# A change to a kernel

A Trainium2 kernel in raw Bass. Each change is traced through the code before it is run; then its result is given, and at the end why.

## The inputs

From the reference program:

~~~python
D_MODEL = 1024
BATCH = 1
SEQ = 256
DEPTH = 2
CHUNK = 64
EPS = 1e-6
N_BRANCHES = 2
D_CONV = D_MODEL
CONV_KERNEL = 31
D_POOL = D_MODEL
POOL_WINDOWS = (2, 4, 8, 16)
N_POOL_GROUPS = len(POOL_WINDOWS)
POOL_GROUP = D_POOL // N_POOL_GROUPS
D_IN = 2 * D_CONV + D_POOL + N_BRANCHES * D_MODEL
N_MOD = 6
PEER_HEADS = 8
PEER_NKEYS = 128
PEER_EXPERTS = PEER_NKEYS * PEER_NKEYS
PEER_DKEY = 256
PEER_DHALF = PEER_DKEY // 2
PEER_TOPK = 16
PEER_BLOCK = 128
kernel_name = "hybrid_gated_conv_pool_peer_encoder"
_drawn_inputs = setup_inputs
def setup_inputs(seed: int = 0) -> dict:
    key = jax.random.key(seed)
    ks = jax.random.split(key, 24)
    f32 = jnp.float32
    L, D = DEPTH, D_MODEL
    nrm = lambda k, shape, s: jax.random.normal(k, shape, f32) * s
    return {
        "x": nrm(ks[0], (BATCH, SEQ, D), 1.0),
        "c": nrm(ks[1], (BATCH, D), 1.0),
        "ada_w": nrm(ks[2], (L, D, N_MOD * D), 0.5 * D ** -0.5),
        "ada_b": nrm(ks[3], (L, N_MOD * D), 0.02),
        "norm1_g": 1.0 + nrm(ks[4], (L, D), 0.05),
        "w_in": nrm(ks[5], (L, D, D_IN), D ** -0.5),
        "b_in": nrm(ks[6], (L, D_IN), 0.02),
        "conv_w": nrm(ks[7], (L, CONV_KERNEL, D_CONV), CONV_KERNEL ** -0.5),
        "conv_b": nrm(ks[8], (L, D_CONV), 0.02),
        "conv_ln_g": 1.0 + nrm(ks[9], (L, D_CONV), 0.05),
        "conv_ln_b": nrm(ks[10], (L, D_CONV), 0.02),
        "w_conv_out": nrm(ks[11], (L, D_CONV, D), D_CONV ** -0.5),
        "pool_w": nrm(ks[12], (L, N_POOL_GROUPS, POOL_GROUP, POOL_GROUP), POOL_GROUP ** -0.5),
        "pool_scale": 0.5 + nrm(ks[13], (L, D_POOL), 0.1),
        "w_out": nrm(ks[14], (L, D, D), D ** -0.5),
        "b_out": nrm(ks[15], (L, D), 0.02),
        "norm2_g": 1.0 + nrm(ks[16], (L, D), 0.05),
        "peer_wq": nrm(ks[17], (L, D, PEER_HEADS * PEER_DKEY), D ** -0.5),
        "peer_keys": nrm(ks[18], (L, PEER_HEADS, 2, PEER_NKEYS, PEER_DHALF), PEER_DHALF ** -0.5),
        "peer_u": nrm(ks[19], (L, PEER_EXPERTS, D), D ** -0.5),
        "peer_v": nrm(ks[20], (L, PEER_EXPERTS, D), 1.0),
        "final_g": 1.0 + nrm(ks[21], (D,), 0.05),
    }
def setup_inputs(seed=0):
    import zlib
    import numpy as np
    out = dict(_drawn_inputs(seed))
    spreads = {}
    factors = {'b_in': 3.423, 'conv_b': 2.781, 'conv_ln_b': 3.377}
    for name, (base, spread) in spreads.items():
        noise = np.random.default_rng([zlib.crc32(name.encode()), seed]).standard_normal(out[name].shape)
        drawn = base * np.exp(spread * noise) if base else spread * noise
        out[name] = __import__('jax').numpy.asarray(drawn.astype(out[name].dtype))
    for name, factor in factors.items():
        out[name] = (out[name] * factor).astype(out[name].dtype)
    return out
~~~

## The kernel

This version passes the check below. Parts that the changes do not touch are left out, as marked.

~~~python
import numpy as np
import concourse.bass as bass
from concourse import mybir
from concourse.alu_op_type import AluOpType as ALU
from contextlib import ExitStack
F32 = mybir.dt.float32
F32R = mybir.dt.float32r
U32 = mybir.dt.uint32
ACT = mybir.ActivationFunctionType
AX = mybir.AxisListType
P = 128
D = 1024
T = 256
DEPTH = 2
KD = D // P
KP = 3
KV = KD - KP
TT = T // P
TAPS = 31
PADC = TAPS - 1
WINDOWS = (2, 4, 8, 16)
PADP = 16
HEADS = 8
HP = 2 * HEADS
NKEYS = 128
TOPK = 16
CHUNKS = NKEYS
EPS = 1e-6
NEG = -3.0e38
SLOTS = 4
SLOT = 2048
SEC = 1024
NB = SEC // SLOTS
CPS = 2
CSEC = SLOTS * CPS
USECS = CHUNKS // CSEC
N_ADA, N_IN = 6, 5
S_ADA01 = 0
S_X = 2
S_CO = 10
S_OUT = 11
S_Y = 12
S_Q1 = 14
S_U = 15
S_V = S_U + USECS
N_SEC = S_V + USECS
W_IN, W_CO, W_OUT, W_Q, N_W = 0, 16, 24, 32, 48
X_SECTIONS = ((("in", 0), ("in", 1), ("ada", 8), ("ada", 9)),
# ... lines 49 to 55 left out
X_PLACE = {block: (S_X + i, s) for i, slots in enumerate(X_SECTIONS) for s, block in enumerate(slots)}
def place(n):
    if n < W_CO:
        return X_PLACE["in", n // 2]
    if n < W_Q:
        return (S_CO if n < W_OUT else S_OUT), n % 8 // 2
    if n < W_Q + KD:
        return S_Y + (n - W_Q) // 4, n % 4 // 2
    return S_Q1, n % 8 // 2
V_N1, V_BIN, V_CB, V_LG, V_LB, V_PS, V_BO, V_N2 = 0, 8, 48, 56, 64, 72, 80, 88
ROWS_A = 96
V_ADAB, V_C, V_FG = ROWS_A, ROWS_A + 48, ROWS_A + 56
ROWS_B = 64
NVEC = ROWS_A + ROWS_B
M_SH1, M_SC1, M_G1, M_SH2, M_SC2, M_G2 = (KD * i for i in range(6))
TG = 4
NTG = T // TG
TB = 4
def build(nc, x, c, ada_w, ada_b, norm1_g, w_in, b_in, conv_w, conv_b, conv_ln_g, conv_ln_b, w_conv_out,
          pool_w, pool_scale, w_out, b_out, norm2_g, peer_wq, peer_keys, peer_u, peer_v, final_g, out):
    ctx = ExitStack()
    with ctx:
        def sb(name, shape, dt=F32, stack=ctx):
            return stack.enter_context(nc.sbuf_tensor(name, shape, dt))
        def sem(name):
            return ctx.enter_context(nc.semaphore(name))
        ring = sb("ring", [P, SLOTS, SLOT])
        x_t = sb("x_t", [P, KD, T])
        ident = sb("ident", [P, P])
        mean_w = sb("mean_w", [P, P])
        iota = sb("iota", [P, P])
        vecs = sb("vecs", [P, DEPTH * NVEC])
        lv = sb("lv", [P, NVEC])
        st_hi = sb("st_hi", [P, 2, D], F32R)
        st_lo = sb("st_lo", [P, 2, D], F32R)
        c_act = sb("c_act", [P, KD])
        mod = sb("mod", [P, 6 * KD])
        amp = sb("amp", [P, 2, KD])
        g1b = sb("g1b", [P, KD])
        inv_n = sb("inv_n", [P, PADP])
        eps = sb("eps", [P, 1])
        ones = sb("ones", [P, 1])
        own = sb("own", [P, 2, TB * TG])
        own_p = sb("own_p", [P, 2, TB * TG])
        ps = ctx.enter_context(nc.psum_tensor("ps", [P, 8, 512], F32))
        def tile(j):
            return ps[:, j % 4, 0:T]
        def co_tile(j):
            return ps[:, 4 + j % 2, 0:T]
        def pair(j):
            return ps[:, j // 2, (j % 2) * T:(j % 2 + 1) * T]
        def weight_tile(s, j):
            return ring[:, s, :].rearrange("p (k n) -> p k n", k=KD)[:, :, (j % 2) * P:(j % 2 + 1) * P]
        def by_group(v):
            return v.rearrange("p (k n) -> p k n", k=KD)
        mix = ExitStack()
        gates_q = sb("gates_q", [P, HP, T], stack=mix)
        keys_t = sb("keys_t", [P, HP, P], stack=mix)
        h = sb("h", [P, KD, T], stack=mix)
        sq = sb("sq", [P, KD, T], stack=mix)
# ... lines 116 to 119 left out
        y_parts = ExitStack()
        y_hi = sb("y_hi", [P, KD, T], F32R, stack=y_parts)
        y_lo = sb("y_lo", [P, KD, T], F32R, stack=y_parts)
        y_parts.close()
        win_a = sb("win_a", [P, KD, PADP + T], stack=mix)
# ... lines 125 to 141 left out
        idx_t = sb("idx_t", [P, 3, T])
        part = ExitStack()
        h_hi = sb("h_hi", [P, KD, T], F32R, stack=part)
        h_lo = sb("h_lo", [P, KD, T], F32R, stack=part)
        part.close()
        hot1 = sb("hot1", [P, 2, TG, P])
# ... lines 148 to 152 left out
        def tail(at, n, dt=F32):
            v = gs[:, R0 + at:R0 + at + n]
            return v if dt is F32 else v.bitcast(dt)
# ... lines 156 to 191 left out
        h_hi_ready = sem("h_hi_ready")
# ... lines 193 to 203 left out
        x_hi_ready = sem("x_hi_ready")
        y_out = sem("y_out")
# ... lines 206 to 212 left out
        x_lo_ready = sem("x_lo_ready")
        z_out = sem("z_out")
        conv_ready = sem("conv_ready")
        cen_mm = sem("cen_mm")
# ... lines 217 to 221 left out
        y_ready = sem("y_ready")
        res_ready = sem("res_ready")
        q_out = sem("q_out")
        score_mm = sem("score_mm")
        score_a = sem("score_a")
        score_v = sem("score_v")
        ut_mm = sem("ut_mm")
        ut_hi = sem("ut_hi")
        ut_lo = sem("ut_lo")
        s_mm = sem("s_mm")
        s_act = sem("s_act")
        logits_ready = sem("logits_ready")
        expo_ready = sem("expo_ready")
        picks_ready = sem("picks_ready")
        picks_mm = sem("picks_mm")
        idx_ready = sem("idx_ready")
        hot1_ready = sem("hot1_ready")
        hot1_last = sem("hot1_last")
        away_ready = sem("away_ready")
        hot2_ready = sem("hot2_ready")
        w_mm = sem("w_mm")
        w_used = sem("w_used")
        v_hi_ready = sem("v_hi_ready")
        v_lo_ready = sem("v_lo_ready")
        pv_mm = sem("pv_mm")
        o_a = sem("o_a")
        o_v = sem("o_v")
        o_mm = sem("o_mm")
        fin_ready = sem("fin_ready")
        def kview(w):
            return w.rearrange("l (k p) n -> l p k n", p=P)
        ada_v, in_v, co_v, wo_v, wq_v = (kview(w) for w in (ada_w, w_in, w_conv_out, w_out, peer_wq))
        u_v, v_v = (w.rearrange("l (c p) d -> l p c d", p=P) for w in (peer_u, peer_v))
# ... lines 255 to 257 left out
        def slot_done(eng, s, l, section, i=0):
            eng.wait_ge(slot_read[s], (l * N_SEC + i) + (section + 2))
        passed = sem("passed")
        def wait_alone(eng, semaphore, value):
            eng.wait_ge(semaphore, value)
            eng.sem_inc(passed, 1)
# ... lines 264 to 268 left out
            def load(l, first, i, s, dst, src):
                sp.wait_ge(slot_read[s], (l * N_SEC + i) + (first + 1))
                sp.dma_start(dst, src).then_inc(ring_full[s], 16)
            def stream(l, first, count, source):
                with sp.Fori(0, count) as i:
                    for s in range(SLOTS):
                        load(l, first, i, s, *source(i, s))
            def columns(l, w):
                return lambda i, s: (ring[:, s, :].rearrange("p (k n) -> p k n", k=KD),
                                     w[l, :, :, bass.ds(i * SEC + s * NB, NB)])
            def experts(l, w):
                return lambda i, s: (ring[:, s, :].rearrange("p (c d) -> p c d", c=CPS),
                                     w[l, :, bass.ds(i * CSEC + s * CPS, CPS), :])
            with sp.Fori(0, DEPTH) as l:
                def mixed(first, count, w, sixth):
                    with sp.Fori(0, count) as i:
                        for s in range(SLOTS):
                            src, at = (w, 0) if s < 2 else (ada_v, sixth * SEC)
                            load(l, first, i, s, ring[:, s, :].rearrange("p (k n) -> p k n", k=KD),
                                 src[l, :, :, bass.ds(i * (2 * NB) + (at + s % 2 * NB), NB)])
                def plain(first, w, section):
                    for s in range(SLOTS):
                        load(l, first, 0, s, *columns(l, w)(section, s))
# ... lines 292 to 307 left out
        def _(pool):
# ... lines 309 to 319 left out
            with pool.Fori(0, DEPTH) as l:
# ... lines 321 to 323 left out
                pool.tensor_tensor(xn[:, :, :], x_t[:, :, :], rs[:, :].unsqueeze(1).broadcast_to([P, KD, T]),
                                   ALU.mult).then_inc(xn_ready, 1)
                wait_alone(pool, tap_ready, l * TAPS + 1)
                for tap in range(1, TAPS):
# ... lines 328 to 330 left out
                    pool.drain()
                wait_alone(pool, z_out, l * (N_IN * KD) + (4 + 3 * KD))
                pool.drain()
                def window(dst, src, g, lo, shift):
                    k = 2 * g
                    end = PADP + T
                    pool.tensor_tensor(dst[:, k:KD, lo:end], src[:, k:KD, lo:end],
                                       src[:, k:KD, lo - shift:end - shift], ALU.add)
                    pool.drain()
# ... lines 340 to 343 left out
                for g, w in enumerate(WINDOWS):
                    v = (win_a, win_b)[g % 2][:, 2 * g:2 * g + 2, PADP:PADP + T]
                    pool.tensor_scalar(v[:, :, w - 1:T], v[:, :, w - 1:T], 1.0 / w, None, ALU.mult)
                    pool.tensor_tensor(v[:, :, 0:w - 1], v[:, :, 0:w - 1],
                                       inv_n[:, 0:w - 1].unsqueeze(1).broadcast_to([P, 2, w - 1]), ALU.mult)
                pool.drain()
                for g, w in enumerate(WINDOWS):
# ... lines 351 to 354 left out
                for j in range(1, KD):
                    pool.wait_ge(sq2_ready, l * KD + (j + 1))
                    last = pool.tensor_tensor(sq[:, 0, :], sq[:, 0, :], sq[:, j, :], ALU.add)
                    if j < KD - 1:
                        pool.drain()
                last.then_inc(sum_ready, 1)
                pool.wait_ge(idx_ready, l + 1)
                wait_alone(pool, s_mm, l * CHUNKS + (CHUNKS + 2))
                def away_rows(i, n):
                    pool.wait_ge(hot2_ready, (l * NTG + i * TB) + (n + 1))
                    pool.tensor_tensor(
                        away[:, n % 2, :, :], iota[:, :].unsqueeze(1).broadcast_to([P, TG, P]),
                        idx_t[:, 2, bass.ds(i * (TB * TG) + n * TG, TG)].unsqueeze(2).broadcast_to([P, TG, P]),
                        ALU.subtract).then_inc(away_ready, 1)
                def weight_turn(i, last=False):
                    pool.drain()
                    pool.tensor_copy(own_p[:, :, :], idx_t[:, 0:2, bass.ds(i * (TB * TG), TB * TG)])
                    pool.drain()
                    for n in range(TB):
                        if not (last and n == TB - 1):
                            away_rows(i, n + 1)
                        wait_alone(pool, w_mm, (l * NTG + i * TB) + (n + 1))
                        t = n * TG + TG - 1
                        pool.tensor_scalar(hot1[:, n % 2, TG - 1, :], iota[:, :], own_p[:, 0, t:t + 1],
                                           own_p[:, 1, t:t + 1], ALU.is_equal, ALU.mult).then_inc(hot1_last, 1)
                away_rows(0, 0)
                with pool.Fori(0, NTG // TB - 1) as i:
                    weight_turn(i)
                weight_turn(NTG // TB - 1, last=True)
        @block.scalar
        def _(act):
            for l in range(DEPTH):
                at = 0
                for w, n in ((norm1_g, 8), (b_in, 40), (conv_b, 8), (conv_ln_g, 8), (conv_ln_b, 8),
                             (pool_scale, 8), (b_out, 8), (norm2_g, 8)):
                    act.dma_start(rows[at:at + n, 2 * l, :], w[l].rearrange("(r p) -> r p", p=P)).then_inc(rows_in, 16)
                    at += n
                act.dma_start(rows[0:48, 2 * l + 1, :], ada_b[l].rearrange("(r p) -> r p", p=P)).then_inc(rows_in, 16)
                act.dma_start(rows[48:56, 2 * l + 1, :], c[0].rearrange("(r p) -> r p", p=P)).then_inc(rows_in, 16)
                act.dma_start(rows[56:64, 2 * l + 1, :], final_g.rearrange("(r p) -> r p", p=P)).then_inc(rows_in, 16)
            act.sem_inc(z_out, 4)
            act.sem_inc(hot2_ready, 2)
            act.sem_inc(s_act, 2)
# ... lines 398 to 400 left out
            def norm_root(l, n, per):
                act.activation(sq[:, :, :], x_t[:, :, :], ACT.Square).then_inc(sq_ready, 1)
                act.wait_ge(mean_mm, l * per + n)
                act.activation(root[:, :], ps[:, 6, 0:T], ACT.Sqrt, bias=eps[:, 0:1]).then_inc(root_ready, 1)
# ... lines 405 to 417 left out
            def square(l, j):
                act.wait_ge(x_sum, l * KD + (j + 1))
                act.activation(sq[:, j, :], x_t[:, j, :], ACT.Square).then_inc(sq2_ready, 1)
            def round_w(l, n):
                section, s = place(n)
                if n % 2 == 0:
                    act.wait_ge(ring_full[s], l * (N_SEC * 16) + (section + 1) * 16)
                act.wait_ge(part_mm, l * N_W + (n + 1))
                act.activation(by_group(st_hi[:, n % 2, :]), weight_tile(s, n), ACT.Copy).then_inc(w_hi, 1)
            with act.Fori(0, DEPTH) as l:
# ... lines 428 to 437 left out
                for k in range(KD):
                    act.activation(h_hi[:, k, :], xn[:, k, :], ACT.Identity, bias=mod[:, M_SH1 + k:M_SH1 + k + 1],
                                   scale=amp[:, 0, k:k + 1]).then_inc(h_hi_ready, 1)
                round_w(l, 0)
                act.wait_ge(h_ready, l * KD + KD)
                for i, (dst, func) in enumerate(((val_y, ACT.Identity), (sq, ACT.Sigmoid), (p_pad, ACT.Identity),
                                                 (gate_a, ACT.Sigmoid), (gate_b, ACT.Sigmoid))):
                    for j in range(KD):
# ... lines 446 to 454 left out
                        act.activation(o, tile(j), func,
                                       bias=lv[:, V_BIN + n:V_BIN + n + 1]).then_inc(z_out, 1)
                        if n >= W_CO:
                            for tap in (2 * (n - W_CO), 2 * (n - W_CO) + 1):
# ... lines 459 to 472 left out
                for j in range(KD):
                    if j + 1 < KD:
                        round_w(l, W_OUT + j + 1)
                    act.wait_ge(part_mm, l * N_W + (W_OUT + j + 3))
                    act.activation(scaled[:, j, :], tile(j), ACT.Identity, bias=g1b[:, j:j + 1],
                                   scale=mod[:, M_G1 + j:M_G1 + j + 1]).then_inc(res_ready, 1)
                    if j:
                        square(l, j - 1)
# ... lines 481 to 483 left out
                for k in range(KD):
                    act.wait_ge(scaled_ready, l * (2 * KD) + (KD + k + 1))
                    act.activation(h_hi[:, k, :], scaled[:, k, :], ACT.Identity,
                                   bias=mod[:, M_SH2 + k:M_SH2 + k + 1]).then_inc(h_hi_ready, 1)
                round_w(l, W_Q)
                for j in range(HP):
                    if j + 1 < HP:
                        round_w(l, W_Q + j + 1)
                    act.wait_ge(part_mm, l * N_W + (W_Q + j + 3))
                    act.activation(q_t[:, j, :], tile(j), ACT.Copy).then_inc(q_out, 1)
                act.wait_ge(score_mm, l * TT + 2)
                act.activation(scores[:, HP * P:2 * HP * P].rearrange("p (b n) -> p b n", n=512),
                               ps[:, 4:8, :], ACT.Copy).then_inc(score_a, 1)
                def round_u(sec, n):
                    sec, n = sec + n // CSEC, n % CSEC
                    cc, b = sec * CSEC + n, n % 2
                    if b == 0:
                        act.wait_ge(ut_mm, (l * (CHUNKS // 2) + sec * (CSEC // 2)) + (n // 2 + 1))
                    else:
                        slot_done(act, n // CPS, l, S_U, sec)
                    act.wait_ge(s_mm, (l * CHUNKS + cc) + 1)
                    act.activation(st_hi[:, b, :].rearrange("p (a n) -> p a n", a=2),
                                   ps[:, 2 * b:2 * b + 2, :], ACT.Copy).then_inc(ut_hi, 1)
                def gelu(cc, b):
                    act.wait_ge(s_mm, (l * CHUNKS + cc) + 3)
                    act.activation(gs[:, bass.ds(cc * T, T)], ps[:, 4 + b, 0:T], ACT.Gelu).then_inc(s_act, 1)
                def u_section(i, last=False):
                    for n in range(CSEC):
                        if not (last and n == CSEC - 1):
                            round_u(i, n + 1)
                        gelu(i * CSEC + n, n % 2)
# ... lines 515 to 522 left out
                with act.Fori(0, NTG // TB) as i:
                    for n in range(TB):
                        b = n % 2
                        act.wait_ge(away_ready, (l * NTG + i * TB) + (n + 1))
                        act.activation(away[:, b, :, :], away[:, b, :, :], ACT.Abs)
                        act.drain()
                        act.wait_ge(w_mm, (l * NTG + i * TB) + (n + 1))
                        act.activation(hot2[:, b, :, :], away[:, b, :, :], ACT.Relu, bias=1.0,
                                       scale=-1.0).then_inc(hot2_ready, 1)
                act.wait_ge(w_used, l * NTG + (NTG + 2))
                with act.Fori(0, USECS) as i:
                    for n in range(CSEC):
# ... lines 535 to 548 left out
        def _(dve):
# ... lines 550 to 558 left out
            def norm_scale(l, n, gain):
                dve.wait_ge(root_ready, n)
                dve.reciprocal(rs[:, :], root[:, :])
                dve.drain()
                for k in range(KD):
                    dve.scalar_tensor_tensor(scaled[:, k, :], x_t[:, k, :], gain(k), rs[:, :], ALU.mult,
                                             ALU.mult).then_inc(scaled_ready, 1)
            wait_alone(dve, c_ready, 1)
            with dve.Fori(0, DEPTH) as l:
# ... lines 568 to 585 left out
                def ada_half(a, q):
                    acc = ada_acc5 if a == 5 else ada_acc[:, a % 2, :]
                    return acc[:, q * 2 * NB:(q + 1) * 2 * NB]
                def ada_between(n, at, section, s, dst):
                    if at <= n < at + 4:
                        ada_steps(section, s, dst, (2 * (n - at), 2 * (n - at) + 1))
                def rest_w(n):
                    section, s = place(n)
                    dve.wait_ge(w_hi, l * N_W + (n + 1))
                    dve.tensor_tensor(by_group(st_lo[:, n % 2, :]), weight_tile(s, n),
                                      by_group(st_hi[:, n % 2, :]).bitcast(F32),
                                      ALU.subtract).then_inc(slot_read[s] if n % 2 else w_lo, 1)
                def take_mod(a0, a1):
                    dve.wait_ge(ada_mm, l * (2 * N_ADA) + 2 * a1)
                    dve.tensor_tensor(mod[:, a0 * KD:a1 * KD], ps[:, 7, a0 * KD:a1 * KD],
                                      lv[:, V_ADAB + a0 * KD:V_ADAB + a1 * KD], ALU.add)
                    dve.drain()
# ... lines 603 to 612 left out
                dve.scalar_tensor_tensor(amp[:, 0, :], mod[:, M_SC1:M_SC1 + KD], 1.0, lv[:, V_N1:V_N1 + KD], ALU.add,
                                         ALU.mult).then_inc(mod_ready, 1)
                dve.drain()
                dve.wait_ge(xn_ready, l + 1)
                for k in range(KD):
                    dve.tensor_scalar(h[:, k, :], xn[:, k, :], amp[:, 0, k:k + 1],
                                      mod[:, M_SH1 + k:M_SH1 + k + 1], ALU.mult, ALU.add).then_inc(h_ready, 1)
                dve.drain()
                for k in range(KD):
                    dve.wait_ge(h_hi_ready, l * (2 * KD) + (k + 1))
                    last = dve.tensor_tensor(h_lo[:, k, :], h[:, k, :], h_hi[:, k, :].bitcast(F32), ALU.subtract)
                last.then_inc(x_lo_ready, 1)
# ... lines 625 to 628 left out
                for j in range(KD):
                    dve.wait_ge(z_out, l * (N_IN * KD) + (4 + KD + j + 1))
                    dve.tensor_tensor(u_pad[:, j, PADC:PADC + T], val_y[:, j, :], sq[:, j, :], ALU.mult).then_inc(glu_ready, 1)
                dve.drain()
                for k in range(KV):
# ... lines 634 to 647 left out
                for k in range(KV):
                    dve.scalar_tensor_tensor(conv[:, k, :], u_pad[:, k, TAPS - 1:TAPS - 1 + T],
                                             cw[:, (TAPS - 1) * KD + k:(TAPS - 1) * KD + k + 1], conv[:, k, :],
                                             ALU.mult, ALU.add).then_inc(conv_ready, 1)
                dve.wait_ge(cen_mm, l + 1)
                for k in range(KD):
# ... lines 654 to 657 left out
                for k in range(KD):
                    dve.tensor_tensor(scaled[:, k, :], conv[:, k, :], rs[:, :], ALU.mult).then_inc(scaled_ready, 1)
                rest_w(W_CO)
                for k in range(KD):
                    dve.wait_ge(conv_act, l * KD + (k + 1))
                    dve.tensor_copy(h_hi[:, k, :], conv[:, k, :]).then_inc(x_hi_ready, 1)
                dve.drain()
                dve.tensor_tensor(h_lo[:, :, :], conv[:, :, :], h_hi[:, :, :].bitcast(F32), ALU.subtract).then_inc(x_lo_ready, 1)
                for j in range(KD):
                    if j % 2 == 0:
                        dve.wait_ge(pool_mm, l * (KD // 2) + (j // 2 + 1))
                    dve.scalar_tensor_tensor(pool_out[:, j, :], pair(j),
                                             lv[:, V_PS + j:V_PS + j + 1], gate_b[:, j, :], ALU.mult,
                                             ALU.mult).then_inc(pool_ready, 1)
                for j in range(KD):
                    if j + 1 < KD:
                        rest_w(W_CO + j + 1)
                    dve.wait_ge(part_mm, l * N_W + (W_CO + j + 3))
                    dve.tensor_tensor(val_y[:, j, :], co_tile(j), gate_a[:, j, :], ALU.mult).then_inc(y_out, 1)
                    dve.drain()
                    dve.tensor_tensor(val_y[:, j, :], val_y[:, j, :], pool_out[:, j, :], ALU.add)
                    dve.drain()
                    dve.tensor_copy(y_hi[:, j, :], val_y[:, j, :]).then_inc(x_hi_ready, 1)
                    dve.drain()
                    last = dve.tensor_tensor(y_lo[:, j, :], val_y[:, j, :], y_hi[:, j, :].bitcast(F32), ALU.subtract)
# ... lines 683 to 686 left out
                dve.scalar_tensor_tensor(amp[:, 1, :], mod[:, M_SC2:M_SC2 + KD], 1.0, lv[:, V_N2:V_N2 + KD],
                                         ALU.add, ALU.mult).then_inc(mod_ready, 1)
                for j in range(KD):
                    if j + 1 < KD:
                        rest_w(W_OUT + j + 1)
                    dve.wait_ge(res_ready, l * KD + (j + 1))
                    dve.tensor_tensor(x_t[:, j, :], x_t[:, j, :], scaled[:, j, :], ALU.add).then_inc(x_sum, 1)
                norm_scale(l, l * 3 + 3, lambda k: amp[:, 1, k:k + 1])
                for k in range(KD):
                    dve.wait_ge(h_hi_ready, l * (2 * KD) + (KD + k + 1))
                    last = dve.scalar_tensor_tensor(h_lo[:, k, :], scaled[:, k, :], mod[:, M_SH2 + k:M_SH2 + k + 1],
                                                    h_hi[:, k, :].bitcast(F32), ALU.add, ALU.subtract)
# ... lines 699 to 705 left out
                dve.wait_ge(score_mm, l * TT + 1)
                dve.tensor_copy(scores[:, 0:HP * P].rearrange("p (b n) -> p b n", n=512), ps[:, 0:4, :]).then_inc(score_v, 1)
                wait_alone(dve, score_a, l + 1)
                def rest_u(cc, b):
                    dve.wait_ge(ut_hi, (l * CHUNKS + cc) + 3)
                    dve.tensor_tensor(st_lo[:, b, :].rearrange("p (a n) -> p a n", a=2), ps[:, 2 * b:2 * b + 2, :],
                                      st_hi[:, b, :].bitcast(F32).rearrange("p (a n) -> p a n", a=2),
                                      ALU.subtract).then_inc(ut_lo, 1)
                def top16(values, spare, n_idx):
                    dve.max(best_v[:, 0:8], values)
                    dve.drain()
                    dve.match_replace(out=spare, in_to_replace=best_v[:, 0:8], in_values=values, imm_value=NEG)
                    dve.max_index(n_idx[:, 0:8], best_v[:, 0:8], values)
                    dve.drain()
                    dve.max(best_v[:, 8:16], spare)
                    dve.drain()
                    dve.max_index(n_idx[:, 8:16], best_v[:, 8:16], spare)
                    dve.drain()
# ... lines 724 to 763 left out
                dve.tensor_tensor(shifted.rearrange("p (g k) -> p g k", **by_head),
                                  logits.rearrange("p (g k) -> p g k", **by_head),
                                  logits.rearrange("p (g k) -> p g k", **by_head)[:, :, 0:1].broadcast_to(
                                      [P, TT * HEADS, TOPK]), ALU.subtract).then_inc(logits_ready, 1)
                with dve.Fori(0, CSEC // 2) as i:
# ... lines 769 to 775 left out
                dve.tensor_tensor(picks[:, T:2 * T].rearrange("p (g k) -> p g k", **by_head),
                                  expo.rearrange("p (g k) -> p g k", **by_head),
                                  total_r.unsqueeze(2).broadcast_to([P, TT * HEADS, TOPK]), ALU.mult).then_inc(picks_ready, 1)
                with dve.Fori(0, CSEC // 2) as i:
                    for n in range(2):
                        rest_u(i * 2 + (11 * CSEC + n), n)
                dve.wait_ge(picks_mm, l + 1)
                dve.tensor_copy(idx_t[:, 0:2, :], ps[:, 6, :].rearrange("p (a t) -> p a t", a=2))
                dve.tensor_copy(idx_t[:, 2, :], ps[:, 7, 0:T]).then_inc(idx_ready, 1)
                with dve.Fori(12, USECS) as i:
                    for n in range(CSEC):
                        rest_u(i * CSEC + n, n % 2)
                def own_rows(first, n):
                    dve.drain()
                    dve.tensor_copy(own[:, :, 0:n], idx_t[:, 0:2, bass.ds(first, n)])
                    dve.drain()
                def hot_rows(n):
                    for k in range(TG - 1):
                        t = n * TG + k
                        last = dve.tensor_scalar(hot1[:, n % 2, k, :], iota[:, :], own[:, 0, t:t + 1],
                                                 own[:, 1, t:t + 1], ALU.is_equal, ALU.mult)
                    last.then_inc(hot1_ready, 1)
                def weigh(g, b):
                    dve.wait_ge(w_mm, (l * NTG + g) + 3)
                    acts = gs[:, :].rearrange("p (c t) -> p t c", t=T)[:, bass.ds(g * TG, TG), :]
                    dve.tensor_tensor(acts, acts, ps[:, b, :].rearrange("p (t c) -> p t c", t=TG),
                                      ALU.mult).then_inc(w_used, 1)
                own_rows(0, 2 * TG)
                dve.wait_ge(s_act, l * CHUNKS + (CHUNKS + 2))
                hot_rows(0)
                hot_rows(1)
                with dve.Fori(0, NTG // TB - 1) as i:
                    own_rows(i * (TB * TG) + 2 * TG, TB * TG)
                    for n in range(TB):
                        weigh(i * TB + n, n % 2)
                        hot_rows(n)
                own_rows(T - 2 * TG, 2 * TG)
                for n in range(TB):
                    weigh(NTG - TB + n, n % 2)
                    if n < 2:
                        hot_rows(n)
                dve.drain()
                with dve.Fori(0, USECS) as i:
                    for n in range(CSEC):
                        b = n % 2
                        dve.wait_ge(v_hi_ready, (l * CHUNKS + i * CSEC) + (n + 1))
                        v = dve.tensor_tensor(st_lo[:, b, :], ring[:, n // CPS, b * D:(b + 1) * D],
                                              st_hi[:, b, :].bitcast(F32), ALU.subtract)
                        if b == CPS - 1:
                            v.then_inc(slot_read[n // CPS], 1)
                        dve.tensor_tensor(p_lo[:, b, :], gs[:, bass.ds(i * (CSEC * T) + n * T, T)],
                                          p_hi[:, b, :].bitcast(F32), ALU.subtract).then_inc(v_lo_ready, 1)
                dve.wait_ge(pv_mm, l * CHUNKS + (CHUNKS + 2))
                dve.tensor_copy(o_sb[:, 1, :].rearrange("p (a n) -> p a n", a=2), ps[:, 2:4, :]).then_inc(o_v, 1)
                dve.wait_ge(o_mm, l + 1)
                for k in range(KD):
                    last = dve.scalar_tensor_tensor(x_t[:, k, :], ps[:, 4 + k // 2, (k % 2) * T:(k % 2 + 1) * T],
                                                    mod[:, M_G2 + k:M_G2 + k + 1], x_t[:, k, :], ALU.mult, ALU.add)
                last.then_inc(x_ready, 1)
            norm_scale(0, 3 * DEPTH + 1, lambda k: vecs[:, V_FG + k:V_FG + k + 1])
            dve.wait_ge(o_mm, DEPTH + 1)
            dve.tensor_copy(o_sb[:, 1, :].rearrange("p (a n) -> p a n", a=2), ps[:, 2:4, :]).then_inc(fin_ready, 1)
        @block.tensor
        def _(pe):
# ... lines 840 to 853 left out
            def to_channels(src):
                for k in range(KD):
                    for a in range(TT):
                        last = pe.transpose(ps[:, 4 + k // 2, (k % 2) * T + a * P:(k % 2) * T + (a + 1) * P],
                                            src[:, a, k * P:(k + 1) * P], ident[:, :])
                return last
            to_channels(xin).then_inc(start_mm, 1)
            pe.wait_ge(c_ready, 1)
            def mean_of(src, bank, before=lambda k: None, first=0):
                for k in range(KD):
                    before(k)
                    last = pe.matmul(ps[:, bank, 0:T], mean_w[:, :], src[:, (first + k) % KD, :], start=(k == 0),
                                     stop=(k == KD - 1))
                return last
            def ada_sum(l, a):
                acc = ada_acc5 if a == 5 else ada_acc[:, a % 2, :]
                for q in range(2):
                    pe.wait_ge(ada_part, l * (2 * N_ADA) + (2 * a + q + 1))
                    for j in range(q * KD // 2, (q + 1) * KD // 2):
                        last = pe.matmul(ps[:, 7, a * KD + j:a * KD + j + 1], acc[:, j * P:(j + 1) * P], ones[:, 0:1],
                                         start=True, stop=True)
                    last.then_inc(ada_mm, 1)
            def split_tile(l, n, before=None, x_hi=h_hi, x_lo=h_lo, out=None):
                b, (section, s) = n % 2, place(n)
                out = tile(n) if out is None else out
                pe.wait_ge(w_hi, l * N_W + (n + 1))
                if before:
                    before()
                for k in range(KD):
                    pe.matmul(out, st_hi[:, b, k * P:(k + 1) * P], x_hi[:, k, :], start=(k == 0), stop=False)
                if b:
                    slot_done(pe, s, l, section)
                else:
                    pe.wait_ge(w_lo, l * (N_W // 2) + (n // 2 + 1))
                for k in range(KD):
                    pe.matmul(out, st_lo[:, b, k * P:(k + 1) * P], x_hi[:, k, :], start=False, stop=False)
                pe.wait_ge(x_lo_ready, l * 4 + (1 if n < W_CO else 2 if n < W_OUT else 3 if n < W_Q else 4))
                for k in range(KD):
                    last = pe.matmul(out, st_hi[:, b, k * P:(k + 1) * P], x_lo[:, k, :], start=False,
                                     stop=(k == KD - 1))
                last.then_inc(part_mm, 1)
            with pe.Fori(0, DEPTH) as l:
                pe.wait_ge(sq_ready, l + 1)
                mean_of(sq, 6).then_inc(mean_mm, 1)
                pe.wait_ge(small_in, l * (5 * 16) + 5 * 16)
                for j in range(HP):
                    pe.transpose(ps[:, j // 4, (j % 4) * P:(j % 4 + 1) * P], keys_n[:, j, :], ident[:, :])
                for i in range(2):
                    last = pe.transpose(ps[:, 4, i * 124:(i + 1) * 124], cw_n[:, i, :], ident[0:124, 0:124])
                last.then_inc(setup_mm, 1)
                ada_sum(l, 0)
                ada_sum(l, 1)
                pe.wait_ge(setup_ready, l + 1)
                pe.wait_ge(h_hi_ready, l * (2 * KD) + KD)
                for n in range(W_CO):
                    split_tile(l, n, lambda: pe.wait_ge(z_out, l * (N_IN * KD) + (n + 1)))
                ada_sum(l, 2)
                pe.wait_ge(h_ready, l * KD + KD)
                for n in range(W_CO, N_IN * KD):
                    section, s = X_PLACE["in", n // 2]
                    if n % 2 == 0:
                        pe.wait_ge(ring_full[s], l * (N_SEC * 16) + (section + 1) * 16)
                    pe.wait_ge(z_out, l * (N_IN * KD) + (n + 1))
                    for k in range(KD):
                        at = k * NB + n % 2 * P
                        last = pe.matmul(tile(n), ring[:, s, at:at + P], h[:, k, :], start=(k == 0), stop=(k == KD - 1))
                    if n % 2:
                        last.then_inc(slot_read[s], 1)
                pe.wait_ge(tap_added, l * (TAPS - 1) + (TAPS - 1))
                mean_of(conv, 5, lambda k: k < KP or pe.wait_ge(conv_ready, l * KV + (k - KP + 1)), KV).then_inc(cen_mm, 1)
                ada_sum(l, 3)
                mean_of(sq, 6, lambda k: pe.wait_ge(sqc_ready, l * KD + (k + 1))).then_inc(mean_mm, 1)
                ada_sum(l, 4)
                pe.wait_ge(pooled_ready, l + 1)
                pe.wait_ge(z_out, l * (N_IN * KD) + (N_IN * KD + 4))
                for j in range(KD):
                    g, half = j // 2, j % 2
                    for k in range(2):
                        last = pe.matmul(pair(j),
                                         pw[:, 2 * g + k, half * P:(half + 1) * P],
                                         (win_a, win_b)[g % 2][:, 2 * g + k, PADP:PADP + T],
                                         start=(k == 0), stop=(k == 1))
                    if half:
                        last.then_inc(pool_mm, 1)
                pe.wait_ge(x_hi_ready, l * (2 * KD) + KD)
                def bank_of(sem_, n, banks):
                    return (lambda: pe.wait_ge(sem_, l * KD + (n % KD - banks + 1))) if n % KD >= banks else None
                for n in range(W_CO, W_OUT):
                    split_tile(l, n, bank_of(y_out, n, 2), out=co_tile(n))
                pe.wait_ge(pool_ready, l * KD + KD)
                pe.wait_ge(x_hi_ready, l * (2 * KD) + 2 * KD)
                for n in range(W_OUT, W_Q):
                    split_tile(l, n, bank_of(res_ready, n, 4), y_hi, y_lo)
                pe.wait_ge(sum_ready, l + 1)
                pe.matmul(ps[:, 6, 0:T], mean_w[:, :], sq[:, 0, :], start=True, stop=True).then_inc(mean_mm, 1)
                pe.wait_ge(h_hi_ready, l * (2 * KD) + 2 * KD)
                for n in range(HP):
                    split_tile(l, W_Q + n, (lambda: pe.wait_ge(q_out, l * HP + (n - 3))) if n >= 4 else None)
                pe.wait_ge(mod_ready, l * 3 + 2)
                ada_sum(l, 5)
                pe.wait_ge(q_out, l * HP + HP)
                pe.wait_ge(mod_ready, l * 3 + 3)
                for a in range(TT):
                    for j in range(HP):
                        last = pe.matmul(ps[:, 4 * a + j // 4, (j % 4) * P:(j % 4 + 1) * P],
                                         q_t[:, j, a * P:(a + 1) * P], keys_t[:, j, :], start=True, stop=True)
                    last.then_inc(score_mm, 1)
                pe.wait_ge(score_v, l + 1)
                pe.wait_ge(score_a, l + 1)
                def turn_u(sec, n):
                    sec, n = sec + n // CSEC, n % CSEC
                    cc, b, s = sec * CSEC + n, n % 2, n // CPS
                    if n % CPS == 0:
                        pe.wait_ge(ring_full[s], (l * N_SEC + sec) * 16 + (S_U + 1) * 16)
                    pe.wait_ge(ut_hi, (l * CHUNKS + cc) + 1)
                    pe.wait_ge(ut_lo, (l * CHUNKS + cc) + 1)
                    for k in range(KD):
                        last = pe.transpose(ps[:, 2 * b + k // 4, (k % 4) * P:(k % 4 + 1) * P],
                                            ring[:, s, b * D + k * P:b * D + (k + 1) * P], ident[:, :])
                    last.then_inc(slot_read[s] if b == CPS - 1 else ut_mm, 1)
                def use_u(sec, n):
                    cc, b = sec * CSEC + n, n % 2
                    o = ps[:, 4 + b, 0:T]
                    pe.wait_ge(s_act, (l * CHUNKS + cc) + 1)
                    pe.wait_ge(ut_hi, (l * CHUNKS + cc) + 3)
                    for k in range(KD):
                        pe.matmul(o, st_hi[:, b, k * P:(k + 1) * P], h_hi[:, k, :], start=(k == 0), stop=False)
                        pe.matmul(o, st_hi[:, b, k * P:(k + 1) * P], h_lo[:, k, :], start=False, stop=False)
                    pe.wait_ge(ut_lo, (l * CHUNKS + cc) + 3)
                    for k in range(KD):
                        last = pe.matmul(o, st_lo[:, b, k * P:(k + 1) * P], h_hi[:, k, :], start=False, stop=(k == KD - 1))
                    last.then_inc(s_mm, 1)
                def u_section(i, last=False):
                    for n in range(CSEC):
                        if not (last and n == CSEC - 1):
                            turn_u(i, n + 1)
                        use_u(i, n)
                turn_u(0, 0)
                with pe.Fori(0, 12) as i:
                    u_section(i)
                pe.wait_ge(picks_ready, l + 1)
                for a in range(3):
                    for t in range(TT):
                        last = pe.transpose(ps[:, 6 + a // 2, (a % 2) * T + t * P:(a % 2) * T + (t + 1) * P],
                                            picks[:, a * T + t * P:a * T + (t + 1) * P], ident[:, :])
                last.then_inc(picks_mm, 1)
                with pe.Fori(12, USECS - 1) as i:
                    u_section(i)
                u_section(USECS - 1, last=True)
                with pe.Fori(0, NTG // TB) as i:
                    for n in range(TB):
                        b = n % 2
                        pe.wait_ge(w_used, (l * NTG + i * TB) + (n + 1))
                        pe.wait_ge(hot1_ready, (l * NTG + i * TB) + (n + 1))
                        pe.wait_ge(hot1_last, (l * NTG + i * TB) + (n + 1))
                        pe.wait_ge(hot2_ready, (l * NTG + i * TB) + (n + 3))
                        for k in range(TG):
                            last = pe.matmul(ps[:, b, k * P:(k + 1) * P], hot2[:, b, k, :], hot1[:, b, k, :],
                                             start=True, stop=True)
                        last.then_inc(w_mm, 1)
                pe.wait_ge(w_used, l * NTG + (NTG + 2))
                def v_section(i, first=False, final=False):
                    for n in range(CSEC):
                        b = n % 2
                        start, stop = first and n == 0, final and n == CSEC - 1
                        pe.wait_ge(v_hi_ready, (l * CHUNKS + i * CSEC) + (n + 1))
                        for a in range(TT):
                            for hf in range(2):
                                pe.matmul(ps[:, 2 * a + hf, :], p_hi[:, b, a * P:(a + 1) * P],
                                          st_hi[:, b, hf * 512:(hf + 1) * 512], start=start, stop=False)
# ... lines 1024 to 1047 left out
_INS = ["x", "c", "ada_w", "ada_b", "norm1_g", "w_in", "b_in", "conv_w", "conv_b", "conv_ln_g", "conv_ln_b",
        "w_conv_out", "pool_w", "pool_scale", "w_out", "b_out", "norm2_g", "peer_wq", "peer_keys", "peer_u",
        "peer_v", "final_g"]
def kernel(**inputs):
# ... lines 1052 to 1055 left out
    for name in _INS:
        a = np.ascontiguousarray(inputs[name])
        arrays[f"in_{name}"] = a
        args.append(nc.dram_tensor(f"in_{name}", a.shape, mybir.dt.from_np(a.dtype), kind="ExternalInput").ap())
    args.append(nc.dram_tensor("out_x", (1, T, D), F32, kind="ExternalOutput").ap())
# ... lines 1061 to 1064 left out
~~~

## The check

Each version is built for the chip and then run in the instruction-level simulator with its race detector on. The run must end, and the outputs must be finite and agree with the reference within bounds. A version can fail by a data race, a semaphore race, a deadlock, NaN or inf, wrong values, a read of memory that it has not written, or a refusal by the build. The simulator fills memory that was never written with NaN and refuses most reads of bytes that still belong to an earlier tile. The race detector takes semaphore waits and drains, with what follows from them, as order. Queue order serves between TensorE's matmuls and transposes, except in the row-tile case below; on another engine it does not order a compute instruction's write after an earlier compute instruction's read, whatever the distance. It also counts as data races, when nothing orders them, two engines on one PSUM bank and 32-partition quadrant, reads included; two matmuls from different row tiles of one tiling mode into one bank and quadrant; and two Pool instructions in which different Q7 cores both read or both write the same 16 partitions, the cores being counted from each operand's start partition. A wait on an engine's compute instruction covers its earlier compute instructions. Most reads of SBUF or PSUM bytes last written under another tensor's name are refused, padding included.

## Change 1, to the kernel above

~~~diff
--- before.py
+++ after.py
@@ -70,7 +70,8 @@
 M_SH1, M_SC1, M_G1, M_SH2, M_SC2, M_G2 = (KD * i for i in range(6))
 TG = 4
 NTG = T // TG
-TB = 4
+TB = 8
+TV = 2
 def build(nc, x, c, ada_w, ada_b, norm1_g, w_in, b_in, conv_w, conv_b, conv_ln_g, conv_ln_b, w_conv_out,
           pool_w, pool_scale, w_out, b_out, norm2_g, peer_wq, peer_keys, peer_u, peer_v, final_g, out):
     ctx = ExitStack()
@@ -96,7 +97,6 @@
         eps = sb("eps", [P, 1])
         ones = sb("ones", [P, 1])
         own = sb("own", [P, 2, TB * TG])
-        own_p = sb("own_p", [P, 2, TB * TG])
         ps = ctx.enter_context(nc.psum_tensor("ps", [P, 8, 512], F32))
         def tile(j):
             return ps[:, j % 4, 0:T]
@@ -236,7 +236,8 @@
         picks_mm = sem("picks_mm")
         idx_ready = sem("idx_ready")
         hot1_ready = sem("hot1_ready")
-        hot1_last = sem("hot1_last")
+        hot1_eq = sem("hot1_eq")
+        hot1_weighted = sem("hot1_weighted")
         away_ready = sem("away_ready")
         hot2_ready = sem("hot2_ready")
         w_mm = sem("w_mm")
@@ -367,16 +368,14 @@
                         idx_t[:, 2, bass.ds(i * (TB * TG) + n * TG, TG)].unsqueeze(2).broadcast_to([P, TG, P]),
                         ALU.subtract).then_inc(away_ready, 1)
                 def weight_turn(i, last=False):
-                    pool.drain()
-                    pool.tensor_copy(own_p[:, :, :], idx_t[:, 0:2, bass.ds(i * (TB * TG), TB * TG)])
-                    pool.drain()
                     for n in range(TB):
                         if not (last and n == TB - 1):
                             away_rows(i, n + 1)
-                        wait_alone(pool, w_mm, (l * NTG + i * TB) + (n + 1))
-                        t = n * TG + TG - 1
-                        pool.tensor_scalar(hot1[:, n % 2, TG - 1, :], iota[:, :], own_p[:, 0, t:t + 1],
-                                           own_p[:, 1, t:t + 1], ALU.is_equal, ALU.mult).then_inc(hot1_last, 1)
+                        pool.wait_ge(hot1_eq, (l * NTG + i * TB) + (n + 1))
+                        pool.tensor_tensor(
+                            hot1[:, n % 2, TV:TG, :], hot1[:, n % 2, TV:TG, :],
+                            idx_t[:, 1, bass.ds(i * (TB * TG) + n * TG + TV, TG - TV)].unsqueeze(2).broadcast_to(
+                                [P, TG - TV, P]), ALU.mult).then_inc(hot1_weighted, 1)
                 away_rows(0, 0)
                 with pool.Fori(0, NTG // TB - 1) as i:
                     weight_turn(i)
@@ -790,7 +789,11 @@
                     dve.tensor_copy(own[:, :, 0:n], idx_t[:, 0:2, bass.ds(first, n)])
                     dve.drain()
                 def hot_rows(n):
-                    for k in range(TG - 1):
+                    dve.tensor_tensor(
+                        hot1[:, n % 2, TV:TG, :], iota[:, :].unsqueeze(1).broadcast_to([P, TG - TV, P]),
+                        own[:, 0, n * TG + TV:(n + 1) * TG].unsqueeze(2).broadcast_to([P, TG - TV, P]),
+                        ALU.is_equal).then_inc(hot1_eq, 1)
+                    for k in range(TV):
                         t = n * TG + k
                         last = dve.tensor_scalar(hot1[:, n % 2, k, :], iota[:, :], own[:, 0, t:t + 1],
                                                  own[:, 1, t:t + 1], ALU.is_equal, ALU.mult)
@@ -809,10 +812,10 @@
                     for n in range(TB):
                         weigh(i * TB + n, n % 2)
                         hot_rows(n)
-                own_rows(T - 2 * TG, 2 * TG)
+                own_rows(T - (TB - 2) * TG, (TB - 2) * TG)
                 for n in range(TB):
                     weigh(NTG - TB + n, n % 2)
-                    if n < 2:
+                    if n < TB - 2:
                         hot_rows(n)
                 dve.drain()
                 with dve.Fori(0, USECS) as i:
@@ -873,13 +876,15 @@
                         last = pe.matmul(ps[:, 7, a * KD + j:a * KD + j + 1], acc[:, j * P:(j + 1) * P], ones[:, 0:1],
                                          start=True, stop=True)
                     last.then_inc(ada_mm, 1)
-            def split_tile(l, n, before=None, x_hi=h_hi, x_lo=h_lo, out=None):
+            def split_tile(l, n, before=None, x_hi=h_hi, x_lo=h_lo, out=None, hi_ready=None):
                 b, (section, s) = n % 2, place(n)
                 out = tile(n) if out is None else out
                 pe.wait_ge(w_hi, l * N_W + (n + 1))
                 if before:
                     before()
                 for k in range(KD):
+                    if n in (0, W_CO, W_OUT, W_Q):
+                        hi_ready(k)
                     pe.matmul(out, st_hi[:, b, k * P:(k + 1) * P], x_hi[:, k, :], start=(k == 0), stop=False)
                 if b:
                     slot_done(pe, s, l, section)
@@ -904,9 +909,9 @@
                 ada_sum(l, 0)
                 ada_sum(l, 1)
                 pe.wait_ge(setup_ready, l + 1)
-                pe.wait_ge(h_hi_ready, l * (2 * KD) + KD)
                 for n in range(W_CO):
-                    split_tile(l, n, lambda: pe.wait_ge(z_out, l * (N_IN * KD) + (n + 1)))
+                    split_tile(l, n, lambda: pe.wait_ge(z_out, l * (N_IN * KD) + (n + 1)),
+                               hi_ready=lambda k: pe.wait_ge(h_hi_ready, l * (2 * KD) + (k + 1)))
                 ada_sum(l, 2)
                 pe.wait_ge(h_ready, l * KD + KD)
                 for n in range(W_CO, N_IN * KD):
@@ -935,20 +940,20 @@
                                          start=(k == 0), stop=(k == 1))
                     if half:
                         last.then_inc(pool_mm, 1)
-                pe.wait_ge(x_hi_ready, l * (2 * KD) + KD)
                 def bank_of(sem_, n, banks):
                     return (lambda: pe.wait_ge(sem_, l * KD + (n % KD - banks + 1))) if n % KD >= banks else None
                 for n in range(W_CO, W_OUT):
-                    split_tile(l, n, bank_of(y_out, n, 2), out=co_tile(n))
+                    split_tile(l, n, bank_of(y_out, n, 2), out=co_tile(n),
+                               hi_ready=lambda k: pe.wait_ge(x_hi_ready, l * (2 * KD) + (k + 1)))
                 pe.wait_ge(pool_ready, l * KD + KD)
-                pe.wait_ge(x_hi_ready, l * (2 * KD) + 2 * KD)
                 for n in range(W_OUT, W_Q):
-                    split_tile(l, n, bank_of(res_ready, n, 4), y_hi, y_lo)
+                    split_tile(l, n, bank_of(res_ready, n, 4), y_hi, y_lo,
+                               hi_ready=lambda k: pe.wait_ge(x_hi_ready, l * (2 * KD) + (KD + k + 1)))
                 pe.wait_ge(sum_ready, l + 1)
                 pe.matmul(ps[:, 6, 0:T], mean_w[:, :], sq[:, 0, :], start=True, stop=True).then_inc(mean_mm, 1)
-                pe.wait_ge(h_hi_ready, l * (2 * KD) + 2 * KD)
                 for n in range(HP):
-                    split_tile(l, W_Q + n, (lambda: pe.wait_ge(q_out, l * HP + (n - 3))) if n >= 4 else None)
+                    split_tile(l, W_Q + n, (lambda: pe.wait_ge(q_out, l * HP + (n - 3))) if n >= 4 else None,
+                               hi_ready=lambda k: pe.wait_ge(h_hi_ready, l * (2 * KD) + (KD + k + 1)))
                 pe.wait_ge(mod_ready, l * 3 + 2)
                 ada_sum(l, 5)
                 pe.wait_ge(q_out, l * HP + HP)
@@ -1005,7 +1010,7 @@
                         b = n % 2
                         pe.wait_ge(w_used, (l * NTG + i * TB) + (n + 1))
                         pe.wait_ge(hot1_ready, (l * NTG + i * TB) + (n + 1))
-                        pe.wait_ge(hot1_last, (l * NTG + i * TB) + (n + 1))
+                        pe.wait_ge(hot1_weighted, (l * NTG + i * TB) + (n + 1))
                         pe.wait_ge(hot2_ready, (l * NTG + i * TB) + (n + 3))
                         for k in range(TG):
                             last = pe.matmul(ps[:, b, k * P:(k + 1) * P], hot2[:, b, k, :], hot1[:, b, k, :],
~~~

### Trace

1. The diff, in order.
 - `TB` goes 4 to 8; new `TV = 2`.
 - `own_p` goes; `own` grows with `TB`.
 - `hot1_last` goes; `hot1_eq` and `hot1_weighted` come.
 - Pool `weight_turn` loses two drains, a copy and the `w_mm` wait. It now multiplies `hot1[:, n % 2, 2:4, :]` in place by `idx_t[:, 1, ...]`.
 - DVE `hot_rows` writes rows 2:4 with one `is_equal` tensor_tensor, and rows 0 and 1 as before.
 - DVE tail: `own_rows` takes the last `TB - 2` groups, and `n < TB - 2`.
 - PE `split_tile` gets `hi_ready(k)`; four full waits become waits per k.
 - PE waits for `hot1_weighted`.

2. Space. `own` was 2·16·4 = 128 bytes per partition and `own_p` another 128; `own` is now 2·32·4 = 256. The sum does not change, and one semaphore is added net.

3. Do the DVE group indices still cover everything? NTG = 64. `own_rows(0, 8)` feeds `hot_rows(0)` and `hot_rows(1)`: groups 0 and 1. Trip i = 0 copies tokens 8..39, and `hot_rows(n)` takes own columns 4n..4n+3, which is group 2+n. Trip i = 3 starts at token 104, group 26. Trip i = 6 copies tokens 200..231, groups 50..57. The tail starts at 256−24 = 232 with 24 columns, and n = 0..5 gives groups 58..63. In total 2+56+6 = 64 calls, so `hot1_eq` and `hot1_ready` gain 64 a layer, matching `l * NTG`. Group 8i+2+n has the parity of n, so the buffer is right. Tail `weigh` runs over groups 56..63.

4. Is `own` overwritten while still read? `own_rows` opens with `dve.drain()` and drains again after the copy. The new tensor_tensor reads `own[:, 0, 4n+2:4n+4]`; n = 7 ends at 32, the extent. The drains order both directions.

5. Do Pool's indices match? Turn i, step n reads `idx_t[:, 1, i*32 + 4n + 2]` for two columns: tokens 2 and 3 of group 8i+n, held in `hot1[n % 2]`. With i = 7, n = 7 that is 254 and 255. `away_rows(i, 8)` at the end of a non-last turn reads tokens 32i+32.. into `away[0]`, parity even, and the last turn skips it. Row 1 was the multiplier in the old tensor_scalar (`own_p[:, 1, ...]`), so the product of a 0/1 row with it gives the same values.

6. Operand legality. On DVE `iota` and `own` are both fp32 SBUF starting at partition 0, shape [P, 2, 128] after broadcast. On Pool all operands are SBUF, partition 0, so each core keeps its own 16 partitions; nothing touches PSUM, which the Trainium skill's GPSIMD page forbids to that engine. A dynamic slice with a broadcast is already the form of `away_rows`.

7. Pool lost its `w_mm` wait: can it touch `hot1` while PE still reads that buffer? The counters `hot2_ready` and `s_act` are visibly seeded with 2, and the waits `w_mm >= g + 3` in `weigh` against PE's g-th step fit a seed of 2 for `w_mm`. So `weigh(g)` passes after matmul group g. `hot_rows` for g+2 follows and raises `hot1_eq`; Pool waits `hot1_eq >= g + 3`. Hence matmul g → DVE equality g+2 → Pool product g+2 → `hot1_weighted` → PE group g+2. For g = 0 and 1 the first write must follow the previous user of the bytes.

8. That previous user is `h_hi`: `part.close()` precedes `hot1`, so the bytes are shared. DVE passes `s_act >= l*128 + 130` before `hot_rows(0)`; every gelu follows its `s_mm`, so PE's `h_hi` reads are over. Rows 0 and 1 are written by DVE under `hot1`, and rows 2 and 3 too before Pool reads them. PE waits on `hot1_ready` and `hot1_weighted`, so no row is read under the old name.

9. Did the removed Pool drains order anything else? `away[b]` for group g+2 waits `hot2_ready >= g + 3`, which with the seed means ACT's Relu of group g, itself after `away_ready` of g. Pool's own writes to `hot1[b]` two groups apart are joined through PE and DVE as in step 7. The product and the neighbouring subtraction write different tensors. The `idx_t` reads are after `idx_ready`; the last one precedes the last `w_mm` through `hot1_weighted`, so later overwrites that follow the final `w_used` also follow it.

10. Is there a cycle? Pool at group g first issues away g+1, needing hot2 g−1, needing matmul g−3. Product g needs equality g, needing matmul g−2. Matmul g needs product g, hot2 g and `w_used` of g−2. Every dependency points to an earlier group or forward within g; the first groups run on the seeds.

11. `split_tile`: is `hi_ready` None somewhere it is called? It is called at n = 0, 16, 24, 32; all four loops pass a lambda, and the W_Q loop passes `W_Q + n`. At each of those n the loop waits for k+1 = 1..8, so all eight parts are ready before the first st_lo matmul and later tiles. `h_hi_ready` is raised by ACT alone and `x_hi_ready` by DVE alone, in order; bases +0 and +8 match the two halves per layer.

12. Did the full waits protect PSUM banks?
 - n = 0, bank 0: `setup_ready` and the `z_out` wait stay. Any ACT copy placed earlier is covered by the first `h_hi_ready`.
 - n = 16, bank 4; n = 17, bank 5, whose mean DVE consumes before the rounding copies, so `x_hi_ready` +1 already covers it.
 - n = 24, bank 0: the `pool_ready` wait for all 8 stays, so the `pair` reads are over; DVE's concurrent reads are on banks 4 and 5.
 - n = 32, bank 0: ACT read the W_OUT tiles before its second `h_hi` series, so +9 covers them.

13. Does a partial wait expose a rewritten operand? DVE writes h_hi[k+1] while PE reads h_hi[k]: different bytes. `y_hi` is written under its own name before each k wait. The weight order moved only so that `w_hi` is waited before x_hi; neither producer waits on this PE tile, and the set of prerequisites at tile end is the same.

14. Lines left out could mention `own_p` or `hot1_last`; the printed uses are all replaced, and `hot1_last` needed no seed at its wait values. The riskiest new access is Pool's in-place product on `hot1`, closed by `hot1_eq` before it and `hot1_weighted` in front of the matmul. No fault was met, so the forecast is a pass.

Verdict before the run: it passes the check (chance of passing: 88 in 100).

### Result

The version passed the check.

## Why change 1 passed

A near version deadlocked:

~~~text
DeadlockException: Deadlock detected!
simulate(): machine quiescent with 8 timeline(s) still parked — deadlock:
  Core 0: DVE waits for PE, PE waits for DVE.
  The program has branches, so an instruction said to be still to come may never run.
  Core 0: DVE is stuck at I-4443 (TensorTensor, kernel.py:804): w_mm (Sem172) is 62 and must be >= 63. PE I-7880 (Matmult, kernel.py:1014) adds 1 on each pass of its loop, and PE is stuck in that loop at I-7915; 7 more instructions would add to it.
[cut]
~~~

From that version to this one (the hunks that bear on the fault; 4 others are left out):

~~~diff
--- before.py
+++ after.py
@@ -813,8 +813,8 @@
                         weigh(i * TB + n, n % 2)
                         hot_rows(n)
-                own_rows(T - 2 * TG, 2 * TG)
+                own_rows(T - (TB - 2) * TG, (TB - 2) * TG)
                 for n in range(TB):
                     weigh(NTG - TB + n, n % 2)
-                    if n < 2:
+                    if n < TB - 2:
                         hot_rows(n)
                 dve.drain()
~~~

The easiest place to break was the DVE tail after `TB` went from 4 to 8. PE needs `hot1_ready` and `hot1_weighted` for all 64 groups of a layer, so `hot_rows` must run 64 times. It does: 2 calls before the loop, 7 × 8 = 56 in it and 6 in the tail, because `if n < TB - 2` and `own_rows(T - (TB - 2) * TG, (TB - 2) * TG)` follow `TB`. The copy starts at token 232, which is group 58.

The near version kept `n < 2`: 2 + 56 + 2 = 60 calls, so groups 60 to 63 were never built. PE's group 60 waits for `hot1_ready` of 61, which stays at 60. The message agrees: `w_mm` is 62, a seed of 2 plus 60 groups, and `weigh` of group 60 needs 63. DVE I-4443 waits for PE, and PE at I-7915 likely waits on `hot1_ready`. The deciding rule comes from the code: increments per layer must equal the count per layer that the waits expect. The near tail also copied from token 248, the wrong group for 58 (the deadlock came before any values were compared).

The new Pool product is held by `hot1_eq` before it and `hot1_weighted` before the matmul.

On a chip. No chip run of this version is shown, and a pass in the simulator leaves that open.

The trace in hindsight. The forecast was right. Step 3 decided it: 2 + 56 + 6 = 64 calls, with the tail at token 232 for groups 58 to 63; steps 7 and 10 supply the order around Pool's product. Step 7 inferred the `w_mm` seed of 2, whose line is left out; the near version's `w_mm` of 62 after 60 groups supports it. Step 8's sharing of bytes between `h_hi` and `hot1` is an inference from `part.close()`, and step 12 rests partly on left-out lines for the earlier readers of banks 0 and 5. The pass settles those doubts for the checker only.

To carry over. When a loop's block size changes in a kernel with a software-pipelined tail, recount prologue, loop and tail calls against the consumer's waits, and check that the tail's start index and literal bounds follow the new size.
